# A change to a kernel

A Trainium2 kernel in Tile for eight cores. Each change is traced through the code before it is run; then its result is given, and at the end why.

## The inputs

From the reference program:

~~~python
D_MODEL = 1024
BATCH = 1
SEQ = 2048
DEPTH = 1
CHUNK = 64
SB_BLOCK = 128
PLE_DIM = 256
MIX_WIDTH = D_MODEL
SB_WIDTH = MIX_WIDTH // 2
ML_WIDTH = MIX_WIDTH - SB_WIDTH
SB_HEADS = 8
SB_HEAD_DIM = SB_WIDTH // SB_HEADS
ML_HEADS = 4
ML_HEAD_DIM = ML_WIDTH // ML_HEADS
CONV_K = 4
EPS = 1e-6
SPLIT_SIZES = (SB_WIDTH, SB_WIDTH, SB_WIDTH, SB_WIDTH, ML_WIDTH, ML_WIDTH, ML_WIDTH, ML_WIDTH, ML_WIDTH, ML_HEADS, ML_HEADS)
N_IN = 4 * SB_WIDTH + 5 * ML_WIDTH + 2 * ML_HEADS
kernel_name = 'hybrid_stickbreaking_mlstm_block'
_drawn_inputs = setup_float32
def setup_float32(seed: int = 0) -> dict:
    key = jax.random.key(0)
    ks = jax.random.split(key, 15)
    nrm = jax.random.normal
    f32 = jnp.float32
    return {
        'x': nrm(ks[0], (BATCH, SEQ, D_MODEL), f32),
        'p': nrm(ks[1], (DEPTH, BATCH, SEQ, PLE_DIM), f32),
        'pre_norm_w': 1.0 + 0.05 * nrm(ks[2], (DEPTH, D_MODEL), f32),
        'w_in': nrm(ks[3], (DEPTH, D_MODEL, N_IN), f32) * D_MODEL ** -0.5,
        'ml_conv_w': nrm(ks[4], (DEPTH, CONV_K, 2 * ML_WIDTH), f32) * CONV_K ** -0.5,
        'ml_conv_b': 0.02 * nrm(ks[5], (DEPTH, 2 * ML_WIDTH), f32),
        'ml_i_bias': 0.1 * nrm(ks[6], (DEPTH, ML_HEADS), f32),
        'ml_f_bias': jnp.linspace(3.0, 6.0, ML_HEADS, dtype=f32)[None, :] + 0.01 * nrm(ks[7], (DEPTH, ML_HEADS), f32),
        'sb_norm_w': 1.0 + 0.05 * nrm(ks[8], (DEPTH, SB_WIDTH), f32),
        'ml_norm_w': 1.0 + 0.05 * nrm(ks[9], (DEPTH, ML_WIDTH), f32),
        'w_out': nrm(ks[10], (DEPTH, MIX_WIDTH, D_MODEL), f32) * MIX_WIDTH ** -0.5,
        'post_norm_w': 1.0 + 0.05 * nrm(ks[11], (DEPTH, D_MODEL), f32),
        'ple_w_up': nrm(ks[12], (DEPTH, PLE_DIM, D_MODEL), f32) * PLE_DIM ** -0.5,
        'ple_w_gate': nrm(ks[13], (DEPTH, D_MODEL, D_MODEL), f32) * D_MODEL ** -0.5,
        'ple_b_gate': 0.02 * nrm(ks[14], (DEPTH, D_MODEL), f32),
    }
def setup_float32(seed=0):
    import zlib
    import numpy as np
    out = dict(_drawn_inputs(seed))
    spreads = {}
    factors = {'ml_conv_b': 5.754, 'ml_i_bias': 64.0, 'ple_b_gate': 22.889}
    for name, (base, spread) in spreads.items():
        noise = np.random.default_rng([zlib.crc32(name.encode()), seed]).standard_normal(out[name].shape)
        drawn = base * np.exp(spread * noise) if base else spread * noise
        out[name] = __import__('jax').numpy.asarray(drawn.astype(out[name].dtype))
    for name, factor in factors.items():
        out[name] = (out[name] * factor).astype(out[name].dtype)
    return out
def setup_inputs():
    return {k: jnp.asarray(v).astype(jnp.bfloat16) for k, v in setup_float32(0).items()}
~~~

## The kernel

This version passes the check below.

~~~python
import math
from contextlib import ExitStack
import concourse.bass as bass
from concourse import mybir
from concourse.libnrt import PhysicalAddress, get_dma_mask_from_physical, logical_to_physical_core_id
AF = mybir.ActivationFunctionType
ALU = mybir.AluOpType
AX = mybir.AxisListType
F32 = mybir.dt.float32
BF = mybir.dt.bfloat16
FH = mybir.dt.float16
EPS = 1e-6
GROUPS = [list(range(8))]
NOSYNC = mybir.DependencyInfo(mybir.DependencyClass.NoSync, mybir.DependencyReason.DATA)
def input_shard_spec():
    return {}
class ActOrder:
    SETS = {AF.Tanh: 0, AF.Exp: 0, AF.Softplus: 1}
    def __init__(self, tc):
        self.tc, self.nc = tc, tc.nc
        self.prev, self.cur, self.which = [], [], None
    def __call__(self, out, in_, func, **kw):
        inst = self.nc.scalar.activation(out, in_, func, **kw)
        s = self.SETS.get(func)
        if s is None:
            return inst
        if s != self.which:
            self.prev, self.cur, self.which = self.cur, [], s
        for p in self.prev:
            self.tc.add_manual_dep(inst.ins, p.ins.name, NOSYNC, reason="act table order")
        self.cur.append(inst)
        return inst
def kernel(tc, ins, outs):
    nc = tc.nc
    out = outs[0]
    x, w_in = ins["x"][0], ins["w_in"][0]
    act = ActOrder(tc)
    with ExitStack() as st:
        con = st.enter_context(tc.sbuf_pool(name="con", bufs=1))
        big = st.enter_context(tc.sbuf_pool(name="big", bufs=2))
        sb = st.enter_context(tc.sbuf_pool(name="sb", bufs=2))
        pj = st.enter_context(tc.psum_pool(name="pj", bufs=2))
        pz = st.enter_context(tc.psum_pool(name="pz", bufs=3))
        po_ = st.enter_context(tc.psum_pool(name="po", bufs=1))
        pm = st.enter_context(tc.psum_pool(name="pm", bufs=2))
        def bank(name):
            return pm.tile([128, 512], F32, tag="pm", name=name)
        def tbank(name):
            return pm.tile([128, 8, 128], BF, tag="pm", name=name)
        ENG = mybir.EngineType
        sched = tc.manual_schedule(engines={ENG.SP, ENG.Activation, ENG.DVE, ENG.Pool, ENG.PE})
        sched.__enter__()
        xt = {}
        fin = [con.tile([128, 1024], BF, name=f"fin{c}") for c in range(2)]
        def load_x(key, row):
            t = sb.tile([128, 1024], BF, tag="xt", bufs=4, name="xt")
            d = nc.sync.dma_start(out=t[:], in_=x[row, :])
            xt[key] = t
            return d
        for t in range(4):
            load_x(t, slice(128 * t, 128 * t + 128))
        pid = nc.sync.partition_id()
        xt["own"] = fin[0]
        nc.sync.dma_start(out=fin[0][:], in_=x[bass.ds(512 + pid * 128, 128), :])
        par = pid % 2
        head = pid // 2
        prew = con.tile([128, 8], BF, name="prew")
        with nc.allow_non_contiguous_dma(reason="small per-channel vector"):
            nc.scalar.dma_start(out=prew[:], in_=ins["pre_norm_w"][0].rearrange("(k p) -> p k", p=128))
        wqk = con.tile([128, 8, 128], BF, name="wqk")
        wml = con.tile([128, 8, 128], BF, name="wml")
        wt = con.tile([128, 8, 322], BF, name="wt")
        wif = con.tile([128, 8, 5], BF, name="wif")
        def wsl(dst, off, n):
            nc.sync.dma_start(out=dst, in_=w_in[:, bass.ds(off, n)].rearrange("(k p) c -> p k c", p=128))
        wsl(wt[:, :, 0:64], pid * 64 + 1024, 64)
        wsl(wt[:, :, 64:128], pid * 64 + 3584, 64)
        wsl(wt[:, :, 128:192], pid * 64 + 1536, 64)
        wsl(wt[:, :, 192:256], pid * 64 + 4096, 64)
        wsl(wt[:, :, 256:320], pid * 64 + 3072, 64)
        with nc.allow_non_contiguous_dma(reason="two gate columns"):
            wsl(wif[:], head + 4608, 5)
        wsl(wqk[:, :, 0:64], pid * 64, 64)
        wsl(wqk[:, :, 64:128], pid * 64 + 512, 64)
        wsl(wml[:], par * 512 + head * 128 + 2048, 128)
        convw = con.tile([128, 4], BF, name="convw")
        convb = con.tile([128, 1], BF, name="convb")
        ifb = con.tile([128, 2], BF, name="ifb")
        choff = par * 512 + head * 128
        with nc.allow_non_contiguous_dma(reason="small per-channel vectors"):
            nc.sync.dma_start(out=ifb[:, 0:1], in_=ins["ml_i_bias"][0:1, bass.ds(head, 1)].to_broadcast([128, 1]))
            nc.sync.dma_start(out=ifb[:, 1:2], in_=ins["ml_f_bias"][0:1, bass.ds(head, 1)].to_broadcast([128, 1]))
            nc.sync.dma_start(out=convw[:], in_=ins["ml_conv_w"][0][:, bass.ds(choff, 128)].rearrange("j p -> p j"))
            nc.sync.dma_start(out=convb[:], in_=ins["ml_conv_b"][0:1, bass.ds(choff, 128)].rearrange("o p -> p o"))
        nc.vector.memset(fin[1][:, 0:512], 0.0)
        warm = con.tile([128, 1], F32, name="warm")
        nc.vector.memset(warm[:], 0.0)
        act(warm[:], warm[:], AF.Tanh)
        C32 = con.tile([128, 65], F32, name="C32")
        nc.vector.memset(C32[:], 0.0)
        m0 = con.tile([1, 1], F32, name="m0")
        nc.vector.memset(m0[:], 0.0)
        mhalf = con.tile([128, 4], F32, name="mhalf")
        nc.vector.memset(mhalf[:], -0.5)
        idb = con.tile([128, 128], BF, name="idb")
        idf = con.tile([128, 128], F32, name="idf")
        for t in (idb, idf):
            nc.gpsimd.memset(t[:], 0.0)
            nc.gpsimd.affine_select(out=t[:], in_=t[:], pattern=[[-1, 128]], compare_op=ALU.not_equal, fill=1.0, base=0, channel_multiplier=1)
        def rsqrt(ssq, n, w, tag="", bufs=2):
            p = ssq.shape[0]
            ms = sb.tile([p, w], F32, tag=f"ms{w}{tag}", name="ms", bufs=bufs)
            nc.vector.tensor_scalar(ms[:], ssq, 1.0 / n, EPS, op0=ALU.mult, op1=ALU.add)
            r = sb.tile([p, w], F32, tag=f"rs{w}{tag}", name="rs", bufs=bufs)
            nc.gpsimd.tensor_tensor(r[:], ms[:], mhalf[0:p, 0:w], ALU.pow)
            return r
        xL = [big.tile([128, 8, 512], BF, tag="xl", bufs=2, name=f"xL{e}") for e in range(2)]
        xG = big.tile([128, 8, 8, 128], BF, tag="xg", bufs=1, name="xG")
        def norm_a(t, after=None):
            junk = sb.tile([128, 1024], BF, tag="junk", bufs=1, name="junk")
            ssq = sb.tile([128, 1], F32, tag="ssq", bufs=3, name="ssq")
            sq = act(junk[:], t[:], AF.Square, accum_out=ssq[:])
            if after is not None:
                tc.add_manual_dep(sq.ins, after.ins.name, NOSYNC, reason="queue order")
            return t, rsqrt(ssq[:], 1024, 1, "x", 3)
        def norm_b(tr, on_act=False):
            t, r = tr
            u = sb.tile([128, 1024], BF, tag="r1k", bufs=2, name="u")
            if on_act:
                nc.scalar.activation(u[:], t[:], AF.Copy, scale=r[:])
            else:
                nc.vector.tensor_scalar(u[:], t[:], r[:], None, op0=ALU.mult)
            tp = tbank("tp")
            for k in range(8):
                nc.tensor.transpose(tp[:, k, :], u[:, 128 * k : 128 * k + 128], idb[:])
            return tp
        def warm_pe(n):
            for _ in range(n):
                w = pz.tile([128, 512], F32, tag="z", name="w")
                nc.tensor.matmul(w[:], fin[1][:, 0:128], fin[1][:, 0:512], start=True, stop=True)
        def norm_c(tp, dst, on_act=False):
            if on_act:
                nc.scalar.copy(dst, tp[:])
            else:
                nc.vector.tensor_copy(dst, tp[:])
        def fold(w, n):
            for k in range(8):
                nc.vector.tensor_scalar(w[:, k, 0:n], w[:, k, 0:n], prewf[:, k : k + 1], None, op0=ALU.mult)
        qk = con.tile([128, 2048], BF, name="qk")
        dup = con.tile([128, 2048], BF, name="dup")
        mlT = con.tile([128, 2, 2048], BF, name="mlT")
        tok = con.tile([128, 16, 322], BF, name="tok")
        gif = con.tile([128, 2, 16], F32, name="gif")
        gz = con.tile([128, 16, 128], BF, name="gz")
        go = con.tile([128, 16, 64], BF, name="go")
        cT = con.tile([128, 16], F32, name="cT")
        eg = con.tile([128, 4, 16], F32, name="eg")
        DT = con.tile([128, 16, 128], BF, name="DT")
        msgS = [con.tile([128, 8, 64], BF, name=f"msgS{c}") for c in range(2)]
        rcvS = [con.tile([128, 8, 64], BF, name=f"rcvS{c}") for c in range(2)]
        msgM = [con.tile([128, 8, 33], F32, name=f"msgM{c}") for c in range(2)]
        rcvM = [con.tile([128, 8, 33], F32, name=f"rcvM{c}") for c in range(2)]
        def bf_view(m):
            return m[:].rearrange("p r f -> p (r f)").bitcast(BF).rearrange("p (r f) -> p r f", r=8)
        evac = {}
        def x_rhs(p, k):
            return xL[p // 3][:, k, :] if p in (0, 3) else xG[:, 4 * (p - 1) : 4 * p, k, :]
        def x_lhs(p, q, k):
            return xL[p // 3][:, k, 128 * q : 128 * q + 128] if p in (0, 3) else xG[:, 4 * (p - 1) + q, k, :]
        def tokens(p):
            for q in range(4):
                i = 4 * p + q
                ps = pj.tile([128, 512], F32, tag="pj", name="ps")
                for k in range(8):
                    nc.tensor.matmul(ps[:, 0:322], x_lhs(p, q, k), wt[:, k, :], start=(k == 0), stop=(k == 7))
                    if k == 3:
                        yield
                evac["t", i] = nc.vector.tensor_copy(tok[:, i, 0:320], ps[:, 0:320])
                nc.vector.tensor_tensor(gif[:, :, i], ps[:, 320:322], ifb[:], ALU.add)
                yield
        mine = sb.tile([128, 8, 128], BF, tag="t8", bufs=2, name="mine")
        aa, bb_ = {}, {}
        prewf = con.tile([128, 8], F32, name="prewf")
        tiles = [(xt[t], xL[0][:, :, 128 * t : 128 * t + 128]) for t in range(4)] + [(xt["own"], mine[:])]
        warm_pe(11)
        for step in range(7):
            if step < 5:
                aa[step] = norm_a(tiles[step][0])
            if 1 <= step < 6:
                bb_[step - 1] = norm_b(aa[step - 1], on_act=step == 5)
                warm_pe(1)
            if step >= 2:
                norm_c(bb_[step - 2], tiles[step - 2][1], on_act=step == 6)
            if step == 1:
                nc.vector.tensor_copy(prewf[:], prew[:])
        warm_pe(2)
        nc.vector.tensor_tensor(wt[:, :, 320:322], wif[:, :, 0:5:4], prewf[:].unsqueeze(2).to_broadcast([128, 8, 2]), ALU.mult)
        fold(wt, 320)
        fold(wqk, 128)
        tk0 = tokens(0)
        for _ in range(4):
            next(tk0)
        fold(wml, 128)
        sched.__exit__(None, None, None)
        with tc.collective(replica_groups=GROUPS, shared_outs=[xG[:]], sems=1) as cc:
            inc = cc.remote_dma_broadcast_einops(
                xG[:].rearrange("p r k t -> p r (k t)"), mine[:].rearrange("p k t -> p (k t)"),
                remote_sem=cc.sems[0], repeat="R p f -> S p R f")
            cc.wait_inc(cc.sems[0], inc, acquire=[xG[:]])
        def norm_T(t, dst):
            norm_c(norm_b(norm_a(t, evac[1])), dst)
        mneg4 = con.tile([128, 4, 128], BF, name="mneg4")
        nc.gpsimd.memset(mneg4[:], 0.0)
        nc.gpsimd.affine_select(out=mneg4[:], in_=mneg4[:], pattern=[[0, 4], [1, 128]], compare_op=ALU.is_ge, fill=-30000.0, base=0, channel_multiplier=-1)
        mstr = con.tile([128, 128], BF, name="mstr")
        nc.gpsimd.memset(mstr[:], 0.0)
        nc.gpsimd.affine_select(out=mstr[:], in_=mstr[:], pattern=[[1, 128]], compare_op=ALU.is_gt, fill=-1e9, base=0, channel_multiplier=-1)
        all8 = con.tile([128, 128], FH, name="all8")
        nc.gpsimd.memset(all8[:], -8.0)
        tri8 = con.tile([128, 128], FH, name="tri8")
        nc.gpsimd.affine_select(out=tri8[:], in_=all8[:], pattern=[[-1, 128]], compare_op=ALU.is_ge, fill=0.0, base=0, channel_multiplier=1)
        sel = con.tile([96, 8], BF, name="sel")
        nc.gpsimd.memset(sel[:], 0.0)
        for g in range(3):
            nc.gpsimd.affine_select(out=sel[:], in_=sel[:], pattern=[[-1, 8]], compare_op=ALU.not_equal, fill=1.0, base=-32 * g, channel_multiplier=1)
        ones8 = con.tile([8, 128], F32, name="ones8")
        nc.vector.memset(ones8[:], 1.0)
        split = {nm: con.tile([96, 128], BF, name=nm) for nm in ("pN", "pc")}
        for t in split.values():
            nc.gpsimd.memset(t[:], 0.0)
        ones1b = con.tile([1, 128], BF, name="ones1b")
        nc.vector.memset(ones1b[:], 1.0)
        LNS = math.log(128 ** -0.5 / 4.0)
        xres = [con.tile([128, 1024], BF, name=f"xres{c}") for c in range(2)]
        ptok = [con.tile([128, 256], BF, name=f"ptok{c}") for c in range(2)]
        nwb = con.tile([128, 1024], BF, name="nwb")
        postw = con.tile([128, 1024], BF, name="postw")
        bg = con.tile([1, 1024], BF, name="bg")
        wu = con.tile([128, 2, 1024], BF, name="wu")
        SYNC = mybir.DependencyInfo(mybir.DependencyClass.Sync, mybir.DependencyReason.DATA)
        def late_loads():
            ds = []
            for c in range(2):
                ds.append(nc.sync.dma_start(out=xres[c][:], in_=x[bass.ds(c * 1024 + pid * 128, 128), :]))
                ds.append(nc.sync.dma_start(out=ptok[c][:], in_=ins["p"][0, 0][bass.ds(c * 1024 + pid * 128, 128), :]))
            ds.append(nc.sync.dma_start(out=wu[:], in_=ins["ple_w_up"][0].rearrange("(k p) c -> p k c", p=128)))
            for e, nm in enumerate(("sb_norm_w", "ml_norm_w")):
                ds.append(nc.sync.dma_start(out=nwb[:, 512 * e : 512 * e + 512], in_=ins[nm][0:1, :].to_broadcast([128, 512])))
            ds.append(nc.sync.dma_start(out=postw[:], in_=ins["post_norm_w"][0:1, :].to_broadcast([128, 1024])))
            ds.append(nc.sync.dma_start(out=bg[:], in_=ins["ple_b_gate"][0:1, :]))
        nc.gpsimd.memset(tok[:, :, 320:321], 1.0)
        rawprev = [None]
        copies = []
        def behind_copies(d):
            for c in copies:
                tc.add_manual_dep(d.ins, c.ins.name, NOSYNC, reason="queue order")
        def sb_features(p):
            ts_ = slice(512 * p, 512 * p + 512)
            ps = pj.tile([128, 512], F32, tag="pj", name="ps")
            for k in range(8):
                nc.tensor.matmul(ps[:], wqk[:, k, :], x_rhs(p, k), start=(k == 0), stop=(k == 7))
                if k == 3:
                    yield
            evac[p] = nc.scalar.copy(qk[:, ts_], ps[:])
            nc.sync.dma_start(out=dup[0:64, ts_], in_=qk[64:128, ts_])
            nc.sync.dma_start(out=dup[64:128, ts_], in_=qk[0:64, ts_])
            yield
        def ml_features(p):
            ts_ = slice(512 * p, 512 * p + 512)
            ps = pj.tile([128, 512], F32, tag="pj", name="ps")
            for k in range(8):
                nc.tensor.matmul(ps[:], wml[:, k, :], x_rhs(p, k), start=(k == 0), stop=(k == 7))
                if k == 3:
                    yield
            raw = sb.tile([128, 515], BF, tag="raw", name="raw")
            if p == 0:
                nc.gpsimd.memset(raw[:, 0:3], 0.0)
            else:
                nc.vector.tensor_copy(raw[:, 0:3], rawprev[0][:, 512:515])
            rawprev[0] = raw
            nc.scalar.copy(raw[:, 3:515], ps[:])
            acc = sb.tile([128, 512], F32, tag="acc", name="acc")
            if p < 2:
                nc.vector.tensor_scalar(acc[:], raw[:, 0:512], convw[:, 0:1], convb[:], op0=ALU.mult, op1=ALU.add)
                for j in range(1, 4):
                    nc.vector.scalar_tensor_tensor(acc[:], raw[:, j : j + 512], convw[:, j : j + 1], acc[:], op0=ALU.mult, op1=ALU.add)
            else:
                nc.gpsimd.tensor_scalar(acc[:], raw[:, 0:512], convw[:, 0:1], convb[:], op0=ALU.mult, op1=ALU.add)
                for j in range(1, 4):
                    prod = sb.tile([128, 512], F32, tag="junk", name="prod", bufs=1)
                    nc.gpsimd.tensor_scalar(prod[:], raw[:, j : j + 512], convw[:, j : j + 1], None, op0=ALU.mult)
                    nc.gpsimd.tensor_tensor(acc[:], acc[:], prod[:], ALU.add)
            accs[p] = acc
            yield
        accs = {}
        def ml_finish(p):
            ts_ = slice(512 * p, 512 * p + 512)
            acc = accs[p]
            sg = sb.tile([128, 512], BF, tag="sg", name="sg")
            act(sg[:], acc[:], AF.Tanh, scale=0.5)
            mlm = sb.tile([128, 512], BF, tag="mlm", name="mlm", bufs=2)
            nc.vector.scalar_tensor_tensor(mlm[:], sg[:], 1.0, acc[:], op0=ALU.add, op1=ALU.mult)
            gat = sb.tile([128, 8, 512], BF, tag="gat", name="gat")
            with tc.collective(replica_groups=GROUPS, shared_outs=[gat[:]], sems=1) as cc:
                inc = cc.remote_dma_broadcast_einops(gat[:], mlm[:], remote_sem=cc.sems[0], repeat="R p f -> S p R f")
                cc.wait_inc(cc.sems[0], inc, acquire=[gat[:]])
            gats[p] = gat
        gats = {}
        def ml_fetch(p):
            ts_, gat = slice(512 * p, 512 * p + 512), gats[p]
            copies.append(nc.sync.dma_start(out=mlT[:, :, ts_], in_=gat[:, bass.ds(head * 2, 2), :]))
        def tokens_act(p):
            g4 = slice(4 * p, 4 * p + 4)
            th = sb.tile([128, 4, 128], BF, tag="th", name="th")
            act(go[:, g4, :], tok[:, g4, 64:128], AF.Tanh, scale=0.5)
            act(th[:], tok[:, g4, 128:256], AF.Tanh, scale=0.5)
            nc.vector.scalar_tensor_tensor(gz[:, g4, :], th[:], 1.0, tok[:, g4, 128:256], op0=ALU.add, op1=ALU.mult)
        def gates_pre(h):
            i8 = slice(8 * h, 8 * h + 8)
            tp = bank("tp")
            for g in range(2):
                nc.tensor.transpose(tp[0:8, 128 * g : 128 * g + 128], gif[:, g, i8], idf[:])
            sp = sb.tile([8, 128], F32, tag="sp8", name="sp", bufs=1)
            act(sp[:], tp[0:8, 128:256], AF.Softplus, scale=-1.0)
            ig = sb.tile([8, 128], F32, tag="ig", name="ig", bufs=1)
            nc.vector.tensor_copy(ig[:], tp[0:8, 0:128])
            return sp, ig
        def gates(h, sp, ig):
            i8 = slice(8 * h, 8 * h + 8)
            nB = sb.tile([8, 128], F32, tag="nB", name="nB", bufs=1)
            nc.vector.tensor_tensor_scan(nB[:], ones8[:], sp[:], 0.0, op0=ALU.mult, op1=ALU.add)
            trio = sb.tile([8, 3, 128], F32, tag="trio", name="trio", bufs=1)
            c = trio[:, 0, :]
            nc.vector.tensor_add(c, ig[:], nB[:])
            Mx = sb.tile([8, 128], F32, tag="Mx", name="Mx", bufs=1)
            nc.vector.tensor_tensor_scan(Mx[:], c, c, -1e30, op0=ALU.max, op1=ALU.max)
            yield
            yield
            rp = bank("rp")
            nc.tensor.transpose(rp[0:1, 0:8], Mx[:, 127:128], idf[0:8, 0:8])
            nc.tensor.transpose(rp[0:1, 8:16], nB[:, 127:128], idf[0:8, 0:8])
            yield
            rows = sb.tile([1, 2, 8], F32, tag="rows", name="rows", bufs=1)
            nc.vector.tensor_copy(rows[:].rearrange("p a b -> p (a b)"), rp[0:1, 0:16])
            mrow = sb.tile([1, 9], F32, tag="mrow", name="mrow", bufs=1)
            nc.vector.tensor_copy(mrow[:, 0:1], m0[:])
            nc.vector.tensor_tensor_scan(mrow[:, 1:9], rows[:, 0, :], rows[:, 1, :], m0[:], op0=ALU.max, op1=ALU.subtract)
            mn = sb.tile([1, 16], F32, tag="mn", name="mn", bufs=1)
            nc.vector.tensor_copy(mn[:, 0:8], mrow[:, 0:8])
            nc.vector.tensor_tensor(mn[:, 8:16], mrow[:, 0:8], rows[:, 0, :], ALU.max)
            nc.vector.tensor_copy(m0[:], mrow[:, 8:9])
            bp = bank("bp")
            nc.tensor.matmul(bp[:, 0:16], ones8[0:1, :], mn[:], start=True, stop=True)
            nc.tensor.matmul(bp[0:8, 16:17], mn[:, 0:8], ones8[0:1, 0:1], start=True, stop=True)
            yield
            mB = sb.tile([128, 17], F32, tag="mB", name="mB", bufs=1)
            nc.vector.tensor_copy(mB[:, 0:16], bp[:, 0:16])
            nc.vector.tensor_copy(mB[0:8, 16:17], bp[0:8, 16:17])
            N = trio[:, 1, :]
            nc.vector.tensor_scalar(N, Mx[:], mB[0:8, 16:17], None, op0=ALU.max)
            nc.vector.tensor_sub(trio[:, 2, :], nB[:], N)
            parts = []
            for nm, s0, mul, add in (("pN", N, -1.0, 0.0), ("pc", c, 1.0, LNS)):
                f = sb.tile([8, 128], F32, tag="f" + nm, name="f" + nm, bufs=1)
                nc.vector.tensor_scalar(f[:], s0, mul, add, op0=ALU.mult, op1=ALU.add)
                pp = split[nm]
                for g in range(3):
                    nc.vector.tensor_copy(pp[32 * g : 32 * g + 8, :], f[:])
                    if g < 2:
                        nc.vector.tensor_sub(f[:], f[:], pp[32 * g : 32 * g + 8, :])
                parts.append(pp)
            yield
            yield
            cp = bank("cp")
            for g in range(3):
                nc.tensor.transpose(cp[:, 8 * g : 8 * g + 8], trio[:, g, :], idf[0:8, 0:8])
            yield
            yield
            nc.vector.tensor_scalar(cT[:, i8], cp[:, 0:8], LNS, None, op0=ALU.add)
            ev = sb.tile([128, 4, 8], F32, tag="ev", name="ev", bufs=1)
            nc.vector.tensor_sub(ev[:, 0, :], mB[:, 0:8], cp[:, 8:16])
            nc.vector.tensor_copy(ev[:, 1, :], cp[:, 16:24])
            nc.vector.tensor_sub(ev[:, 2, :], cT[:, i8], mB[:, 8:16])
            nc.vector.tensor_sub(ev[:, 3, :], mB[:, 0:8], mB[:, 8:16])
            act(eg[:, :, i8], ev[:], AF.Exp)
            for g in range(2):
                dp = bank("dp")
                nc.tensor.matmul(dp[:], idb[:], mneg4[:].rearrange("p a b -> p (a b)"), start=True, stop=False)
                for j in range(4):
                    i = 4 * g + j
                    js = slice(128 * j, 128 * j + 128)
                    nc.tensor.matmul(dp[:, js], sel[:, i : i + 1].to_broadcast([96, 128]), parts[0][:], start=False, stop=False)
                    nc.tensor.matmul(dp[:, js], parts[1][:], sel[:, i : i + 1].to_broadcast([96, 128]), start=False, stop=(j == 3))
                act(DT[:, 8 * h + 4 * g : 8 * h + 4 * g + 4, :].rearrange("p a b -> p (a b)"), dp[:], AF.Exp)
                yield
        def ml_group(g, m):
            i4 = slice(4 * g, 4 * g + 4)
            q4 = slice((4 * g) % 8, (4 * g) % 8 + 4)
            t0 = 512 * g
            qT = lambda j: mlT[:, 0, t0 + 128 * j : t0 + 128 * j + 128]
            kT = lambda j: mlT[:, 1, t0 + 128 * j : t0 + 128 * j + 128]
            tp = tbank("tp")
            for j in range(4):
                nc.tensor.transpose(tp[:, j, :], kT(j), idb[:])
            kt = sb.tile([128, 4, 128], BF, tag="kt", name="kt", bufs=1)
            nc.scalar.copy(kt[:], tp[:, 0:4, :])
            yield
            s = bank("s")
            for j in range(4):
                nc.tensor.matmul(s[:, 128 * j : 128 * j + 128], kT(j), qT(j), start=True, stop=True)
            yield
            W = sb.tile([128, 4, 128], BF, tag="W", name="W", bufs=1)
            nc.vector.tensor_mul(W[:].rearrange("p a b -> p (a b)"), s[:], DT[:, i4, :].rearrange("p a b -> p (a b)"))
            vw = sb.tile([128, 4, 65], BF, tag="vw", name="vw", bufs=1)
            nc.vector.tensor_tensor(vw[:], tok[:, i4, 256:321], eg[:, 2, i4].unsqueeze(2).to_broadcast([128, 4, 65]), ALU.mult)
            yield
            cp = bank("cp")
            for j in range(4):
                nc.tensor.matmul(cp[:, 65 * j : 65 * j + 65], kt[:, j, :], vw[:, j, :], start=True, stop=True)
            yield
            yield
            Cb = sb.tile([128, 4, 65], BF, tag="Cb", name="Cb", bufs=1)
            for j in range(4):
                i = 4 * g + j
                nc.vector.tensor_copy(Cb[:, j, :], C32[:])
                nc.vector.scalar_tensor_tensor(C32[:], C32[:], eg[:, 3, i : i + 1], cp[:, 65 * j : 65 * j + 65], op0=ALU.mult, op1=ALU.add)
            yield
            ni = bank("ni")
            for j in range(4):
                nc.tensor.matmul(ni[:, 65 * j : 65 * j + 65], qT(j), Cb[:, j, :], start=True, stop=True)
            yield
            num = sb.tile([128, 4, 65], F32, tag="num", name="num", bufs=1)
            v4 = lambda b: b[:, 0:260].rearrange("p (a b) -> p a b", a=4)
            nc.vector.tensor_tensor(num[:], v4(ni), eg[:, 0, i4].unsqueeze(2).to_broadcast([128, 4, 65]), ALU.mult)
            n = bank("n")
            for j in range(4):
                nc.tensor.matmul(n[:, 65 * j : 65 * j + 65], W[:, j, :], tok[:, 4 * g + j, 256:321], start=True, stop=True)
            yield
            nc.vector.tensor_tensor(num[:], num[:], v4(n), ALU.add)
            den = sb.tile([128, 4], F32, tag="den", name="den", bufs=1)
            nc.vector.scalar_tensor_tensor(den[:], num[:, :, 64], -1.0, eg[:, 1, i4], op0=ALU.mult, op1=ALU.max)
            nc.vector.tensor_tensor(den[:], den[:], num[:, :, 64], ALU.max)
            rd = sb.tile([128, 4], F32, tag="rd", name="rd", bufs=1)
            nc.vector.reciprocal(rd[:], den[:])
            hg = sb.tile([128, 4, 64], F32, tag="hg", name="hg", bufs=1)
            nc.vector.scalar_tensor_tensor(hg[:], go[:, i4, :], 1.0, rd[:].unsqueeze(2).to_broadcast([128, 4, 64]), op0=ALU.add, op1=ALU.mult)
            hh = sb.tile([128, 4, 64], F32, tag="hh", name="hh", bufs=1)
            nc.vector.tensor_tensor(hh[:], num[:, :, 0:64], hg[:], ALU.mult)
            nc.vector.tensor_tensor(hg[:], hh[:], hh[:], ALU.mult)
            nc.vector.tensor_reduce(m[:, q4, 32:33], hg[:], AX.X, ALU.add)
            nc.vector.tensor_tensor(bf_view(m)[:, q4, 0:64], hh[:], gz[:, i4, 64:128], ALU.mult)
            yield
        def zpair(s, b, last):
            zs = []
            for bb in (b, b - 1):
                c0 = 128 * max(0, bb - 4 * s)
                z = pz.tile([128, 512], F32, tag="z", name="z")
                if bb >= 4 * s:
                    nc.tensor.matmul(z[:, c0 : c0 + 128], idb[:], mstr[:], start=True, stop=False)
                zs.append((bb, c0, z))
            for e, (bb, c0, z) in enumerate(zs):
                ks = slice(128 * bb, 128 * bb + 128)
                diag = bb >= 4 * s
                for c1, c2 in ((c0 + 128, 512), (c0, c0 + 128)) if diag else ((0, 512),):
                    if c1 == c2:
                        continue
                    qs = slice(512 * s + c1, 512 * s + c2)
                    lh, rh = (dup[0:64, ks], qk[0:64, qs]) if e == 0 else (qk[64:128, ks], dup[64:128, qs])
                    nc.tensor.matmul(z[:, c1:c2], lh, rh, start=not diag, stop=last and c1 in (0, c0))
            return zs
        def sb_keep(s):
            spt = sb.tile([128, 12 + 4 * (s % 2), 512], FH, tag=f"spt{s % 2}", name="spt", bufs=1)
            kept[s] = spt
            nc.gpsimd.memset(spt[:, 4 * s + 3, 256:384], 0.0)
            for b in range(4 * s + 3, 0, -2):
                for bb, c0, z in zpair(s, b, True):
                    act(spt[:, bb, c0:512], z[:, c0:512], AF.Softplus, scale=0.125)
                yield
        def sb_attend(s, m):
            spt = kept[s]
            o = po_.tile([128, 4, 64], F32, tag="o", name="o")
            R = None
            def weigh(todo):
                for bb, c0, aT in todo:
                    for j in range(c0 // 128, 4):
                        nc.tensor.matmul(o[:, j, :], aT[:, 128 * j : 128 * j + 128], tok[:, bb, 0:64], start=(bb == 4 * s + 3), stop=(bb == 0 and j == 3))
            before = []
            for b in range(4 * s + 3, 0, -2):
                now = []
                for bb, c0, z in zpair(s, b, False):
                    r0 = min(512, c0 + 128) if bb >= 4 * s else 0
                    if bb == 4 * s + 2:
                        R = spt[:, bb + 1, :]
                    elif bb < 4 * s + 2:
                        Rn = sb.tile([128, 512], FH, tag="R", bufs=3, name="R")
                        nc.vector.tensor_tensor(Rn[:, r0:512], spt[:, bb + 1, r0:512], R[:, r0:512], ALU.add)
                        if bb >= 4 * s:
                            nc.vector.memset(Rn[:, r0 - 128 : r0], 0.0)
                        R = Rn[:]
                    if bb < 4 * s + 3:
                        nc.tensor.matmul(z[:, r0:512], all8[:], R[:, r0:512], start=False, stop=False)
                    nc.tensor.matmul(z[:, c0:512], tri8[:], spt[:, bb, c0:512], start=False, stop=True)
                    aT = sb.tile([128, 512], BF, tag="aT", bufs=4, name="aT")
                    act(aT[:, c0:512], z[:, c0:512], AF.Exp, scale=0.125)
                    now.append((bb, c0, aT))
                    if bb == b:
                        yield
                weigh(before)
                before = now
                yield
            weigh(before)
            i4 = slice(4 * s, 4 * s + 4)
            q4 = slice((4 * s) % 8, (4 * s) % 8 + 4)
            sq = sb.tile([128, 4, 64], F32, tag="hh", name="sq", bufs=1)
            act(sq[:], o[:], AF.Square)
            ssq = sb.tile([128, 4], F32, tag="ssq4", name="ssq", bufs=1)
            nc.vector.tensor_reduce(ssq[:].unsqueeze(2), sq[:], AX.X, ALU.add)
            r = rsqrt(ssq[:], 64, 4, "s")
            on = sb.tile([128, 4, 64], F32, tag="on", name="on", bufs=1)
            nc.vector.tensor_tensor(on[:], o[:], gz[:, i4, 0:64], ALU.mult)
            (nc.vector if s == 3 else nc.gpsimd).tensor_tensor(m[:, q4, :], on[:], r[:].unsqueeze(2).to_broadcast([128, 4, 64]), ALU.mult)
            yield
        kept = {}
        def exchange(src, dst):
            with tc.collective(replica_groups=GROUPS, shared_outs=[dst[:]], sems=1) as cc:
                inc = cc.remote_dma_broadcast_einops(dst[:], src[:], remote_sem=cc.sems[0], rearrange="R p S f -> S p R f")
                cc.wait_inc(cc.sems[0], inc, acquire=[dst[:]])
        pT = [con.tile([128, 2, 128], BF, name=f"pT{c}") for c in range(2)]
        def ple_T(c):
            tp = tbank("tp")
            for k in range(2):
                nc.tensor.transpose(tp[:, k, :], ptok[c][:, 128 * k : 128 * k + 128], idb[:])
            nc.vector.tensor_scalar(pT[c][:], tp[:, 0:2, :], 0.5, None, op0=ALU.mult)
        late = {}
        def tail_ml_norm(c):
            y = rcvM[c]
            sq = sb.tile([128, 4], F32, tag="sq4", name="sq4")
            yq = y[:].rearrange("p (h two) f -> p h two f", two=2)
            nc.vector.tensor_add(sq[:], yq[:, :, 0, 32], yq[:, :, 1, 32])
            r4 = rsqrt(sq[:], 512, 4, "t")
            yn = sb.tile([128, 4, 128], BF, tag="yn", name="yn", bufs=2)
            for h in range(4):
                nc.vector.scalar_tensor_tensor(
                    yn[:, h, :].rearrange("p (two f) -> p two f", two=2), bf_view(y)[:, 2 * h : 2 * h + 2, 0:64], r4[:, h : h + 1],
                    nwb[:, 512 + 128 * h : 640 + 128 * h].rearrange("p (two f) -> p two f", two=2), op0=ALU.mult, op1=ALU.mult)
            yns[c] = yn
        yns = {}
        def tail_ml(c):
            wo, yn = late["wom"], yns[c]
            yT = sb.tile([128, 4, 128], BF, tag="yT", name="yT", bufs=1)
            tp = tbank("tp")
            for k in range(4):
                nc.tensor.transpose(tp[:, k, :], yn[:, k, :], idb[:])
            nc.scalar.copy(yT[:], tp[:, 0:4])
            yield
            po = [pj.tile([128, 512], F32, tag="pj", name="po") for _ in range(2)]
            for h in range(2):
                for k in range(4):
                    nc.tensor.matmul(po[h][:], yT[:, k, :], wo[:, k, 512 * h : 512 * h + 512], start=(k == 0), stop=False)
                yield
            pos[c] = po
        pos = {}
        def tail(c):
            po, wo = pos[c], late["wos"]
            yn = sb.tile([128, 512], BF, tag="yn", name="yn", bufs=2)
            nc.vector.tensor_mul(yn[:], rcvS[c][:].rearrange("p r f -> p (r f)"), nwb[:, 0:512])
            yT = sb.tile([128, 4, 128], BF, tag="yT", name="yT", bufs=1)
            tp = tbank("tp")
            for k in range(4):
                nc.tensor.transpose(tp[:, k, :], yn[:, 128 * k : 128 * k + 128], idb[:])
            nc.vector.tensor_copy(yT[:], tp[:, 0:4])
            yield
            yield
            ssq = sb.tile([128, 2], F32, tag="ssqo", name="ssqo")
            for h in range(2):
                for k in range(4):
                    nc.tensor.matmul(po[h][:], yT[:, k, :], wo[:, k, 512 * h : 512 * h + 512], start=False, stop=(k == 3))
                junk = sb.tile([128, 1024], BF, tag="junk", bufs=1, name="junk")
                act(junk[:, 0:512], po[h][:], AF.Square, accum_out=ssq[:, h : h + 1])
                yield
            pns = [sb.tile([128, 512], F32, tag="acc", name="pn") for _ in range(2)]
            nc.vector.tensor_tensor(pns[0][:], po[0][:], postw[:, 0:512], ALU.mult)
            s1 = sb.tile([128, 1], F32, tag="s1", name="s1")
            nc.vector.tensor_add(s1[:], ssq[:, 0:1], ssq[:, 1:2])
            r = rsqrt(s1[:], 1024, 1, "t")
            nc.vector.tensor_tensor(pns[1][:], po[1][:], postw[:, 512:1024], ALU.mult)
            yield
            yield
            yield
            hbs[c] = hb = sb.tile([128, 1024], BF, tag="r1k", bufs=2, name="hb")
            hTs[c] = hT = sb.tile([128, 8, 128], BF, tag="t8", bufs=2, name="hT")
            if c:
                gate_up(c)
                warm_pe(6)
            for h in range(2):
                hs = slice(512 * h, 512 * h + 512)
                nc.vector.scalar_tensor_tensor(hb[:, hs], pns[h][:], r[:], xres[c][:, hs], op0=ALU.mult, op1=ALU.add)
                tp = tbank("tp")
                for k in range(4):
                    nc.tensor.transpose(tp[:, k, :], hb[:, 512 * h + 128 * k : 512 * h + 128 * k + 128], idb[:])
                if c:
                    warm_pe(2)
                if h == 0:
                    nc.scalar.copy(hT[:, 0:4], tp[:, 0:4])
                else:
                    nc.vector.tensor_copy(hT[:, 4:8], tp[:, 0:4])
                yield
        hbs, hTs, pus = {}, {}, {}
        def gate_up(c):
            pus[c] = []
            for h in range(2):
                hs = slice(512 * h, 512 * h + 512)
                pu = pz.tile([128, 512], F32, tag="z", name="pu")
                for k in range(2):
                    nc.tensor.matmul(pu[:], pT[c][:, k, :], wu[:, k, hs], start=(k == 0), stop=(k == 1))
                pus[c].append(pu)
        def tail_gate(c):
            hb, hT = hbs[c], hTs[c]
            for hs in PIECES[c]:
                h, w, lo = hs.start // 512, hs.stop - hs.start, slice(hs.start % 512, hs.start % 512 + hs.stop - hs.start)
                if c:
                    pu = pus[c][h][:, lo]
                else:
                    pu = pj.tile([128, 512], F32, tag="pj", name="pu")
                    for k in range(2):
                        nc.tensor.matmul(pu[:], pT[c][:, k, :], wu[:, k, hs], start=(k == 0), stop=(k == 1))
                    pu = pu[:]
                    yield
                pg = pj.tile([128, 512], F32, tag="pj", name="pg")
                nc.tensor.matmul(pg[:, 0:w], ones1b[:], bg[:, hs], start=True, stop=False)
                for k in range(8):
                    nc.tensor.matmul(pg[:, 0:w], hT[:, k, :], late[f"wg{h}"][:, k, lo], start=False, stop=(k == 7))
                    if k == 3 and not c:
                        yield
                g = sb.tile([128, 512], BF, tag="sg", name="g")
                act(g[:, 0:w], pg[:, 0:w], AF.Tanh, scale=0.5)
                t = sb.tile([128, 512], F32, tag="acc", name="t")
                nc.vector.scalar_tensor_tensor(t[:, 0:w], g[:, 0:w], 1.0, pu, op0=ALU.add, op1=ALU.mult)
                nc.vector.tensor_add(fin[c][:, hs], t[:, 0:w], hb[:, hs])
                yield
        def output_all(c):
            for h in range(2):
                hs = slice(512 * h, 512 * h + 512)
                og = sb.tile([128, 8, 512], BF, tag="gat", name="og")
                with tc.collective(replica_groups=GROUPS, shared_outs=[og[:]], sems=1) as cc:
                    inc = cc.remote_dma_broadcast_einops(og[:], fin[c][:, hs], remote_sem=cc.sems[0], repeat="R p f -> S p R f")
                    cc.wait_inc(cc.sems[0], inc, acquire=[og[:]])
                nc.sync.dma_start(out=out[0, 1024 * c : 1024 * c + 1024, hs].rearrange("(r p) f -> p r f", p=128), in_=og[:])
        PIECES = ((slice(0, 512), slice(512, 1024)), tuple(slice(256 * e, 256 * e + 256) for e in range(4)))
        def output_rank0(c):
            pieces = PIECES[c]
            bufs = [sb.tile([128, 8, 512], BF, tag="gat", name="og") for _ in range(2)]
            og = [bufs[hs.start // 512][:, :, hs.start % 512 : hs.start % 512 + hs.stop - hs.start] for hs in pieces]
            rows = out[0, 1024 * c : 1024 * c + 1024, :]
            for hs in PIECES[0]:
                nc.sync.dma_start(out=rows[0:128, hs], in_=fin[c][:, hs])
            with tc.collective(replica_groups=GROUPS, shared_outs=[o[:] for o in bufs], sems=len(pieces)) as cc:
                for arm in tc.SwitchCoreId([mybir.EngineType.Pool]):
                    rank = arm.logical % 8
                    root = logical_to_physical_core_id(arm.logical - rank, arm.node_id_4, trn_type="TRN2")
                    mask = lambda phys: get_dma_mask_from_physical(phys, root)
                    if rank:
                        to = PhysicalAddress.from_phys(root, node_id=arm.node_id_4)
                        for o, sem, hs in zip(og, cc.sems, pieces):
                            cc.remote_dma(o[:, rank, :], fin[c][:, hs], remote_sem=sem, pid=to.pnc, routing_id=to.rid, dma_engine_mask=mask(arm.pa.phys))
                    else:
                        total = 0
                        for r in range(1, 8):
                            total += bin(mask(logical_to_physical_core_id(arm.logical + r, arm.node_id_4, trn_type="TRN2"))).count("1")
                        cc.wait_entry_barrier(synchronizes=[o[:] for o in bufs])
                        for o, sem, hs in zip(og, cc.sems, pieces):
                            cc.wait_inc(sem, total, acquire=[o])
                            nc.gpsimd.dma_start(out=rows[128:1024, hs].rearrange("(r p) f -> p r f", p=128), in_=o[:, 1:8, :])
        def load_wo_ml():
            late["wom"] = t = big.tile([128, 4, 1024], BF, tag="xl", bufs=2, name="wom")
            behind_copies(nc.sync.dma_start(out=t[:], in_=ins["w_out"][0][512:1024, :].rearrange("(k p) c -> p k c", p=128)))
        def load_wg(h, dst):
            behind_copies(nc.sync.dma_start(out=dst, in_=ins["ple_w_gate"][0][:, 512 * h : 512 * h + 512].rearrange("(k p) c -> p k c", p=128)))
            late[f"wg{h}"] = dst
        def load_wo_sb_wg():
            t = big.tile([128, 2, 4096], BF, tag="xg", bufs=1, name="wosg")
            late["wos"] = t[:, 0, :].rearrange("p (k c) -> p k c", k=4)
            behind_copies(nc.sync.dma_start(out=late["wos"], in_=ins["w_out"][0][0:512, :].rearrange("(k p) c -> p k c", p=128)))
            load_wg(0, t[:, 1, :].rearrange("p (k c) -> p k c", k=8))
        def load_wg1():
            t = big.tile([128, 8, 512], BF, tag="xl", bufs=2, name="wg1")
            load_wg(1, t[:])
        def chain(*gens):
            for g in gens:
                yield from g() if callable(g) else g
        def call(f, *a):
            f(*a)
            return
            yield
        def run(main, *others):
            owed = [0.0] * len(others)
            for _ in main:
                for e, (g, rate) in enumerate(others):
                    owed[e] += rate
                    while owed[e] > 0.999:
                        owed[e] -= 1.0
                        next(g, None)
        for t in range(12, 16):
            d = load_x(t, slice(128 * t, 128 * t + 128))
            tc.add_manual_dep(d.ins, evac["t", 1].ins.name, SYNC, reason="late load")
        with tc.manual_schedule(engines={ENG.PE, ENG.Pool, ENG.SP}):
            def last_tiles():
                for t in range(12, 16):
                    norm_T(xt[t], xL[1][:, :, 128 * (t - 12) : 128 * (t - 11)])
                    yield
            run(tk0)
            tokens_act(0)
            run(chain(sb_features(0), ml_features(0), sb_features(1)))
            late_loads()
            ml_finish(0)
            keep = chain(iter([0]), sb_keep(0), sb_keep(1))
            lt = chain(iter([0, 0, 0]), last_tiles())
            bulk = chain(tokens(1), ml_features(1))
            run(bulk, (keep, 0.8), (lt, 0.6))
            run(chain(keep, lt))
            gp = gates_pre(0)
            ml_finish(1)
            load_wo_ml()
            ml_fetch(0)
            tokens_act(1)
            nc.gpsimd.tensor_scalar(nwb[:, 0:512], nwb[:, 0:512], 0.5, None, op0=ALU.mult)
            nc.gpsimd.tensor_scalar(nwb[:, 512:1024], nwb[:, 512:1024], 0.25, None, op0=ALU.mult)
            bulk = chain(ml_features(2), call(ml_fetch, 1), sb_features(2), sb_features(3), ml_features(3))
            lat = chain(gates(0, *gp), ml_group(0, msgM[0]), ml_group(1, msgM[0]), call(exchange, msgM[0], rcvM[0]))
            run(chain(sb_attend(0, msgS[0]), sb_attend(1, msgS[0])), (bulk, 0.7), (lat, 0.9))
            exchange(msgS[0], rcvS[0])
            run(bulk, (lat, 1))
            for c in range(2):
                ple_T(c)
            keep = chain(sb_keep(2), sb_keep(3))
            run(chain(tokens(2), call(load_wo_sb_wg), tokens(3)), (keep, 0.7), (lat, 1.2))
            run(keep, (lat, 1))
            gp = gates_pre(1)
            load_wg1()
            lat = chain(lat, gates(1, *gp), call(ml_fetch, 2), ml_group(2, msgM[1]), call(ml_fetch, 3), ml_group(3, msgM[1]), call(exchange, msgM[1], rcvM[1]), chain(lambda: tl), call(tail_ml_norm, 1))
            tl = chain(iter([0]), call(ml_finish, 2), iter([0]), call(tokens_act, 2), iter([0] * 3), call(tokens_act, 3), iter([0] * 4), call(tail_ml_norm, 0), iter([0, 0]), call(ml_finish, 3), chain(lambda: tail_ml(0)), chain(lambda: tail(0)), chain(lambda: tail_gate(0)))
            run(chain(sb_attend(2, msgS[1]), sb_attend(3, msgS[1])), (lat, 1.15), (tl, 1))
            exchange(msgS[1], rcvS[1])
            run(chain(lat, tl))
            warm_pe(2)
            run(tail_ml(1))
            warm_pe(4)
            output_all(0)
            run(chain(tail(1), chain(lambda: tail_gate(1))))
        output_rank0(1)
~~~

## The check

Each version is built for the chip and then run in the instruction-level simulator with its race detector on. The run must end, and the outputs must be finite and agree with the reference within bounds. A version can fail by a data race, a semaphore race, a deadlock, NaN or inf, wrong values, a read of memory that it has not written, or a refusal by the build. The simulator fills memory that was never written with NaN and refuses most reads of bytes that still belong to an earlier tile. Tile gives a tile its slot at its first write; tiles of one tag take their slots in the order in which the code first writes them, while other ready work may be reordered; a deadlock over slots is found when the kernel is built.

## Change 1, to the kernel above

~~~diff
--- before.py
+++ after.py
@@ -134,9 +134,9 @@
             for k in range(8):
                 nc.tensor.transpose(tp[:, k, :], u[:, 128 * k : 128 * k + 128], idb[:])
             return tp
-        def warm_pe(n):
+        def warm_pe(n, late_=False):
             for _ in range(n):
-                w = pz.tile([128, 512], F32, tag="z", name="w")
+                w = bank("w") if late_ else pz.tile([128, 512], F32, tag="z", name="w")
                 nc.tensor.matmul(w[:], fin[1][:, 0:128], fin[1][:, 0:512], start=True, stop=True)
         def norm_c(tp, dst, on_act=False):
             if on_act:
@@ -540,7 +540,7 @@
             r4 = rsqrt(sq[:], 512, 4, "t")
             yn = sb.tile([128, 4, 128], BF, tag="yn", name="yn", bufs=2)
             for h in range(4):
-                nc.vector.scalar_tensor_tensor(
+                late["yn"] = nc.vector.scalar_tensor_tensor(
                     yn[:, h, :].rearrange("p (two f) -> p two f", two=2), bf_view(y)[:, 2 * h : 2 * h + 2, 0:64], r4[:, h : h + 1],
                     nwb[:, 512 + 128 * h : 640 + 128 * h].rearrange("p (two f) -> p two f", two=2), op0=ALU.mult, op1=ALU.mult)
             yns[c] = yn
@@ -576,14 +576,16 @@
                 for k in range(4):
                     nc.tensor.matmul(po[h][:], yT[:, k, :], wo[:, k, 512 * h : 512 * h + 512], start=False, stop=(k == 3))
                 junk = sb.tile([128, 1024], BF, tag="junk", bufs=1, name="junk")
-                act(junk[:, 0:512], po[h][:], AF.Square, accum_out=ssq[:, h : h + 1])
+                act(junk[:, 0:512], po[h][:], AF.Square, scale=1.0 / 32.0, accum_out=ssq[:, h : h + 1])
                 yield
             pns = [sb.tile([128, 512], F32, tag="acc", name="pn") for _ in range(2)]
             nc.vector.tensor_tensor(pns[0][:], po[0][:], postw[:, 0:512], ALU.mult)
-            s1 = sb.tile([128, 1], F32, tag="s1", name="s1")
-            nc.vector.tensor_add(s1[:], ssq[:, 0:1], ssq[:, 1:2])
-            r = rsqrt(s1[:], 1024, 1, "t")
-            nc.vector.tensor_tensor(pns[1][:], po[1][:], postw[:, 512:1024], ALU.mult)
+            ms = sb.tile([128, 1], F32, tag="s1", name="ms")
+            mi = nc.vector.scalar_tensor_tensor(ms[:], ssq[:, 0:1], EPS, ssq[:, 1:2], op0=ALU.add, op1=ALU.add)
+            r = sb.tile([128, 1], F32, tag="s2", name="r")
+            nc.gpsimd.tensor_tensor(r[:], ms[:], mhalf[:, 0:1], ALU.pow)
+            p1 = nc.vector.tensor_tensor(pns[1][:], po[1][:], postw[:, 512:1024], ALU.mult)
+            tc.add_manual_dep(p1.ins, mi.ins.name, NOSYNC, reason="queue order")
             yield
             yield
             yield
@@ -591,15 +593,13 @@
             hTs[c] = hT = sb.tile([128, 8, 128], BF, tag="t8", bufs=2, name="hT")
             if c:
                 gate_up(c)
-                warm_pe(6)
+                warm_pe(6, True)
             for h in range(2):
                 hs = slice(512 * h, 512 * h + 512)
                 nc.vector.scalar_tensor_tensor(hb[:, hs], pns[h][:], r[:], xres[c][:, hs], op0=ALU.mult, op1=ALU.add)
                 tp = tbank("tp")
                 for k in range(4):
                     nc.tensor.transpose(tp[:, k, :], hb[:, 512 * h + 128 * k : 512 * h + 128 * k + 128], idb[:])
-                if c:
-                    warm_pe(2)
                 if h == 0:
                     nc.scalar.copy(hT[:, 0:4], tp[:, 0:4])
                 else:
@@ -614,29 +614,39 @@
                 for k in range(2):
                     nc.tensor.matmul(pu[:], pT[c][:, k, :], wu[:, k, hs], start=(k == 0), stop=(k == 1))
                 pus[c].append(pu)
+            banks = [pz.tile([128, 512], F32, tag="z", name="pg"), po_.tile([128, 512], F32, tag="o", name="pg"), pj.tile([128, 512], F32, tag="pj", name="pg"), pj.tile([128, 512], F32, tag="pj", name="pg")]
+            pgs[c] = banks
+            for pg, hs in zip(banks, PIECES[c]):
+                nc.tensor.matmul(pg[:, 0 : hs.stop - hs.start], ones1b[:], bg[:, hs], start=True, stop=False)
+        pgs = {}
+        def gate_out(c, hs, pg, pu):
+            w = hs.stop - hs.start
+            g = sb.tile([128, 512], BF, tag="sg", name="g")
+            act(g[:, 0:w], pg[:, 0:w], AF.Tanh, scale=0.5)
+            t = sb.tile([128, 512], F32, tag="acc", name="t")
+            d = nc.vector.scalar_tensor_tensor(t[:, 0:w], g[:, 0:w], 1.0, pu, op0=ALU.add, op1=ALU.mult)
+            if c == 0 and "yn" in late and hs.start:
+                tc.add_manual_dep(d.ins, late["yn"].ins.name, NOSYNC, reason="queue order")
+            nc.vector.tensor_add(fin[c][:, hs], t[:, 0:w], hbs[c][:, hs])
         def tail_gate(c):
-            hb, hT = hbs[c], hTs[c]
-            for hs in PIECES[c]:
+            hT = hTs[c]
+            for e, hs in enumerate(PIECES[c]):
                 h, w, lo = hs.start // 512, hs.stop - hs.start, slice(hs.start % 512, hs.start % 512 + hs.stop - hs.start)
                 if c:
-                    pu = pus[c][h][:, lo]
+                    pu, pg = pus[c][h][:, lo], pgs[c][e]
                 else:
                     pu = pj.tile([128, 512], F32, tag="pj", name="pu")
                     for k in range(2):
                         nc.tensor.matmul(pu[:], pT[c][:, k, :], wu[:, k, hs], start=(k == 0), stop=(k == 1))
                     pu = pu[:]
                     yield
-                pg = pj.tile([128, 512], F32, tag="pj", name="pg")
-                nc.tensor.matmul(pg[:, 0:w], ones1b[:], bg[:, hs], start=True, stop=False)
+                    pg = pj.tile([128, 512], F32, tag="pj", name="pg")
+                    nc.tensor.matmul(pg[:, 0:w], ones1b[:], bg[:, hs], start=True, stop=False)
                 for k in range(8):
                     nc.tensor.matmul(pg[:, 0:w], hT[:, k, :], late[f"wg{h}"][:, k, lo], start=False, stop=(k == 7))
                     if k == 3 and not c:
                         yield
-                g = sb.tile([128, 512], BF, tag="sg", name="g")
-                act(g[:, 0:w], pg[:, 0:w], AF.Tanh, scale=0.5)
-                t = sb.tile([128, 512], F32, tag="acc", name="t")
-                nc.vector.scalar_tensor_tensor(t[:, 0:w], g[:, 0:w], 1.0, pu, op0=ALU.add, op1=ALU.mult)
-                nc.vector.tensor_add(fin[c][:, hs], t[:, 0:w], hb[:, hs])
+                gate_out(c, hs, pg, pu)
                 yield
         def output_all(c):
             for h in range(2):
@@ -737,12 +747,11 @@
             run(keep, (lat, 1))
             gp = gates_pre(1)
             load_wg1()
-            lat = chain(lat, gates(1, *gp), call(ml_fetch, 2), ml_group(2, msgM[1]), call(ml_fetch, 3), ml_group(3, msgM[1]), call(exchange, msgM[1], rcvM[1]), chain(lambda: tl), call(tail_ml_norm, 1))
+            lat = chain(lat, gates(1, *gp), call(ml_fetch, 2), ml_group(2, msgM[1]), call(ml_fetch, 3), ml_group(3, msgM[1]), call(exchange, msgM[1], rcvM[1]), iter([0] * 3), call(tail_ml_norm, 1))
             tl = chain(iter([0]), call(ml_finish, 2), iter([0]), call(tokens_act, 2), iter([0] * 3), call(tokens_act, 3), iter([0] * 4), call(tail_ml_norm, 0), iter([0, 0]), call(ml_finish, 3), chain(lambda: tail_ml(0)), chain(lambda: tail(0)), chain(lambda: tail_gate(0)))
             run(chain(sb_attend(2, msgS[1]), sb_attend(3, msgS[1])), (lat, 1.15), (tl, 1))
             exchange(msgS[1], rcvS[1])
             run(chain(lat, tl))
-            warm_pe(2)
             run(tail_ml(1))
             warm_pe(4)
             output_all(0)
~~~

### Trace

1. Hunks in order.
 - `warm_pe(n, late_=False)`: a late call writes `bank("w")` (PSUM tag "pm", 2 banks) instead of tag "z" (3 banks).
 - `tail_ml_norm`: each `scalar_tensor_tensor` instruction is stored as `late["yn"]`.
 - `tail`: Square gains `scale=1.0 / 32.0`. `rsqrt(..., "t")` of width 1 becomes `ms` (tag "s1"), `r` (new tag "s2") and a Pool `pow`. A NOSYNC edge runs from `mi` to `p1`.
 - `tail`, c=1: `warm_pe(6, True)`; both `warm_pe(2)` in the h loop are gone.
 - `gate_up`: four more PSUM tiles, z, o, pj, pj, each opened by a bias matmul. `pgs` is new.
 - `gate_out` is split out, with an edge from `late["yn"]` for c=0.
 - `tail_gate`: c=1 uses `pgs[c][e]`.
 - Schedule: `chain(lambda: tl)` in `lat` becomes `iter([0] * 3)`; `warm_pe(2)` before `tail_ml(1)` goes.

2. Norm arithmetic. Before: r = (S/1024 + EPS)^-0.5, with S the sum of squares over both halves. Now each half accumulates (po/32)^2, which is its share of S/1024. `mi` computes (ssq0 + EPS) + ssq1 = S/1024 + EPS, and the Pool `pow` with `mhalf[:, 0:1]` = -0.5 gives the same r. All operands of the `pow` are SBUF, [128,1], F32, so GpSimd is never asked for PSUM. `mi` has two SBUF inputs, both starting at partition 0, so the quadrant warning does not bite. `p1` has one PSUM input, within the limit that the Trainium skill's PSUM page sets for VectorE. Values agree.

3. Edge `mi` → `p1`. Both are DVE. `mi` needs `ssq[:, 1:2]`, hence the Square of `po[1]`, hence PE. Does any of these wait on `p1`? The Square and `p1` only read `po[1]`. The next writer of those pj banks comes later in PE order. No cycle.

4. PSUM slots at c=1. Pools: pj 2, pz 3, po 1, pm 2, eight banks in all. `gate_up(1)` is traced in order: two `pu` (z1, z2), then pg z3, o, pj, pj.
 - z: the earlier holders are the `warm_pe(4)` tiles, written by PE and read by nobody, so they free themselves. z is then full with three. Does any later z allocation follow? `warm_pe(6, True)` goes to pm and the loop's `warm_pe(2)` is removed, so none does.
 - o: the last holder is `o` of `sb_attend(3)`, read by the Square and by the `on` multiply, all traced before `tail(1)`. [128,512] F32 is exactly one bank.
 - pj: held by `pos[1]`. Their readers are two Squares and the two `pns` multiplies, all traced before `gate_up(c)`. The bias matmuls wait for `p1`, which needs only earlier PE work.
 - After `gate_up`, c=1 allocates no pj: the `pu` and `pg` allocations sit in the `else`.

5. Does the early bias matmul survive as an open group? Each pg has its own bank. It is opened by `start=True` on columns 0:256 of 128 partitions, and the eight k matmuls with `start=False` name the same columns. No other `start=True` reaches those four banks in between: the warm matmuls and hb transposes are in pm, and the `pu` matmuls are in two other z banks. By the PSUM page the bits stay set, so the bias is added once. Index pairing: `zip(banks, PIECES[c])` and `enumerate(PIECES[c])` walk the same four pieces (0, 256, 512, 768). Good.

6. Late warm matmuls in pm. The tile before them is `tp` of the yn transposes, read by `nc.vector.tensor_copy(yT[:], ...)`. Six `w` tiles then rotate two slots with only PE as accessor. The following hb `tp` tiles need a slot after a PE write only. Operands: `fin[1][:, 0:512]` is zeroed by the memset and written by `gate_out(1, ...)` only later; that write waits on the tracked read. No starvation.

7. Order of the generators, the main risk. The new `lat`: the old one has 10 + 9 + 9 yields. It got 12 nexts (14 × 0.9) and 19 more (16 × 1.2), 31 > 28, so it is exhausted. The new part is gates 10, `ml_group` 9 + 9 = 28, then the exchange of `msgM[1]`, three yields, then `tail_ml_norm(1)` at next 32. The main loop has 13 + 17 = 30 yields, so `lat` reaches next 32 in trip 28 (32.2) and ends by trip 30.
 `tl`: 1, 2, 5, 9 (then `tail_ml_norm(0)`), 11, `tail_ml(0)` to 14, `tail(0)` to 23, `tail_gate(0)` pieces to 26 and 29. In trip 28 `lat` runs before `tl`, which stands at yield 27. Thus `tail_ml_norm(1)` is traced after `tail(0)` and before the second piece's `gate_out` at next 29. `tl` ends within 30 trips, so removing it from `lat` drops nothing; `run(chain(lat, tl))` would also drain it.

8. Tag "yn", 2 slots. Trace order: norm(0), tail(0), norm(1), tail(1). The third waits for norm(0)'s tile, last read by the `tail_ml(0)` transposes, already traced. The fourth waits for tail(0)'s tile, last read by its transposes. `yns[1]` stays live until `tail_ml(1)`. Enough.

9. Who writes `rcvM[1]` before `tail_ml_norm(1)` reads it? `call(exchange, msgM[1], rcvM[1])` precedes it in the same chain, with `cc.wait_inc(..., acquire=[dst[:]])`. `ml_group(3)` has filled `msgM[1]`. Ordered.

10. The `late["yn"]` edge. At the second piece of c=0, `late["yn"]` is norm(1)'s last DVE instruction, traced earlier. d therefore waits behind norm(1), which waits on the M exchange. Can that exchange need d? It needs `msgM[1]` from every core, fed by `ml_group` 2 and 3 and their gathers. d feeds `fin[0]`, used only by `output_all(0)`. On the in-order Pool program, norm(1)'s `pow` follows the exchange and precedes the `pow` of `sb_attend(3)`; no Pool instruction ahead of it depends on d. PE reaches the need for d only at `tail_ml(1)`'s pj tiles, after the second-piece matmuls. Even the other case, `late["yn"]` from norm(0), would be an edge to an old instruction. No cycle.

11. Remaining pieces. The "acc" and "sg" tags keep their tiles in the old order per chunk: two `pns`, then t. `hbs[c]` is set in `tail` before `gate_out`. `pgs` and `PIECES` are bound before any generator calls them. The SBUF balance is one small tag in ("s2") and two out (the width-1 "t" pair of `rsqrt`), so no growth. The two removed `warm_pe` uses carried no result and no wait that another instruction used.

12. Bank conflicts at c=1: ACT reads pg in one bank while PE accumulates into a different one, and both quarter pieces of a half only read the `pu` bank through DVE after its group closed. Tile's tracked dependencies order writer before reader in each bank.

13. Weighing: no fault was found. The riskiest new access is the bias write into the two pj banks that held `pos[1]`; it is closed by `p1` and the Squares being traced before `gate_up(c)`, with no later pj allocation. Next is the forward edge on `late["yn"]`, closed by step 10. The forecast is a pass.

Verdict before the run: it passes the check (chance of passing: 90 in 100).

### Result

The version passed the check.

## Why change 1 passed

A near version deadlocked:

~~~text
concourse.bass_interp.DeadlockException: Deadlock detected!
Tile w_2150 (needed by I-2151, InstMatmult from kernel.py::140) is waiting for a slot of tag 'z' of pool 'pz' (bufs=3); all of that tag's slots are held by pg_2142, pu_2136, pu_2139.
If the tiles on a line above must be live at the same time, raise bufs= for their tag or give some of them another tag.
Core 0, ins I-2153, InstMatmult from kernel.py::140 deadlocked waiting for instruction I-2151, InstMatmult from kernel.py::140 to start in instruction I-2153
Core 0, ins I-2155, InstMatmult from kernel.py::140 deadlocked waiting for instruction I-2153, InstMatmult from kernel.py::140 to start in instruction I-2155
[cut]
~~~

From that version to this one:

~~~diff
--- before.py
+++ after.py
@@ -135,7 +135,7 @@
                 nc.tensor.transpose(tp[:, k, :], u[:, 128 * k : 128 * k + 128], idb[:])
             return tp
-        def warm_pe(n):
+        def warm_pe(n, late_=False):
             for _ in range(n):
-                w = pz.tile([128, 512], F32, tag="z", name="w")
+                w = bank("w") if late_ else pz.tile([128, 512], F32, tag="z", name="w")
                 nc.tensor.matmul(w[:], fin[1][:, 0:128], fin[1][:, 0:512], start=True, stop=True)
         def norm_c(tp, dst, on_act=False):
@@ -594,5 +594,5 @@
             if c:
                 gate_up(c)
-                warm_pe(6)
+                warm_pe(6, True)
             for h in range(2):
                 hs = slice(512 * h, 512 * h + 512)
~~~

The easiest place to break was tag "z" of pool `pz`, `bufs=3`. For c=1, `gate_up(c)` now fills all three slots: two `pu` tiles and the first entry of `banks`, `pz.tile([128, 512], F32, tag="z", name="pg")`. That `pg` gets its `k` matmuls and its Tanh only in `tail_gate(1)`, and the `pu` tiles are read only by `gate_out`. The `k` matmuls come after the `w` matmuls and the `hb` transposes on the PE queue, whose order is fixed by `tc.manual_schedule`, and the reads in `gate_out` wait for those `k` matmuls.

The line that keeps this right is `warm_pe(6, True)`, which sends the warm-up tiles to `bank("w")`, tag "pm", whose earlier tiles are released by work already traced.

The near version differs only there and in the `late_` argument of `warm_pe` that this call uses: it kept `warm_pe(6)`, which writes tag "z". Its message says that `w_2150` waits for a slot of tag 'z' held by `pg_2142`, `pu_2136` and `pu_2139`, and that the following matmuls from the same line wait on it. Since the `w` matmuls stand ahead of the work that would release those slots, no slot can free. The deciding rule, that a tile needs a free slot of its tag, comes from the message.

In the passing version the loop's `warm_pe(2)` is gone too, so no "z" tile follows `gate_up(1)`.

On a chip. No chip run of this version is shown, and a pass in the simulator leaves that open.

The trace in hindsight. The forecast was right. Step 4 decided it: "z is then full with three", and no later "z" allocation; step 6 placed the late tiles in "pm".

Step 11 is right on SBUF: "two out (the width-1 "t" pair of `rsqrt`), so no growth". Tag "s1" stays and "s2" comes in, both with the default two buffers, while `ms1t` and `rs1t` go. That is one tag in and two out.



The pass settles the doubt of step 10 about the `late["yn"]` edge for this build, and that the slot orders of steps 4, 6 and 8 build without a deadlock.

To carry over. When a change opens accumulation tiles early and they fill every slot of a PSUM tag, check each later allocation of that tag on the same fixed-order engine before the tiles' last readers, warm-up matmuls included.
